# A change to a kernel

A Trainium2 kernel in raw Bass. Each change is traced through the code before it is run; then its result is given, and at the end why.

## The inputs

From the reference program:

~~~python
D_MODEL = 2048
BATCH = 1
SEQ = 256
DEPTH = 1
DEC_BATCH = 8
DEC_SEQ = 1
PAST_LEN = 2048
PAGE_SIZE = 128
HEAD_DIM = 128
MIX_WIDTH = D_MODEL
NSA_WIDTH = MIX_WIDTH // 2
GDN_WIDTH = MIX_WIDTH - NSA_WIDTH
NSA_HEADS = NSA_WIDTH // HEAD_DIM
NSA_KV_HEADS = max(1, NSA_HEADS // 4)
NSA_GROUP = NSA_HEADS // NSA_KV_HEADS
KV_WIDTH = NSA_KV_HEADS * HEAD_DIM
CMP_BLOCK = 32
SEL_BLOCK = 64
CMP_PER_SEL = SEL_BLOCK // CMP_BLOCK
SEL_TOPN = 16
WINDOW = 512
NSA_Q_BLOCK = 64
CMP_HIDDEN = HEAD_DIM
GDN_HEADS = GDN_WIDTH // HEAD_DIM
CONV_WIDTH = 4
GDN_CHUNK = 64
PEER_HEADS = 8
PEER_NKEYS = 128
PEER_N_EXPERTS = PEER_NKEYS * PEER_NKEYS
PEER_QDIM = 256
PEER_TOPK = 16
PEER_BLOCK = 128
NORM_EPS = 1e-6
NEG_INF = -1e30
FORCE_SCORE = 1e4
IN_SPLITS = (NSA_WIDTH, 2 * KV_WIDTH, 2 * KV_WIDTH, 2 * KV_WIDTH, 3 * NSA_HEADS,
             3 * GDN_WIDTH, GDN_WIDTH, GDN_HEADS, GDN_HEADS)
IN_COLS = sum(IN_SPLITS)
kernel_name = 'hybrid_nsa_gdn_peer_adaln_step'
~~~

The reference program's inputs, by name, type and shape:

~~~text
x_prompt: float32 [1, 256, 2048]
x_sample: float32 [8, 1, 2048]
cache_cmp_kv: float32 [1, 160, 128, 2, 2, 128]
cache_sel_kv: float32 [1, 160, 128, 2, 2, 128]
state_win_kv: float32 [1, 8, 512, 2, 2, 128]
state_conv: float32 [1, 8, 3, 3072]
state_gdn: float32 [1, 8, 8, 128, 128]
page_table: int32 [8, 16]
c_prompt: float32 [1, 2048]
c_sample: float32 [8, 2048]
w_ada: float32 [1, 2048, 12288]
b_ada: float32 [1, 12288]
norm_mix: float32 [1, 2048]
norm_ffn: float32 [1, 2048]
w_in: float32 [1, 2048, 6696]
cmp_pe: float32 [1, 2, 32, 128]
cmp_w1: float32 [1, 2, 32, 128, 128]
cmp_b1: float32 [1, 2, 128]
cmp_w2: float32 [1, 2, 128, 128]
conv_w: float32 [1, 4, 3072]
gdn_a_log: float32 [1, 8]
gdn_dt_bias: float32 [1, 8]
gdn_norm: float32 [1, 128]
w_out: float32 [1, 2048, 2048]
peer_wq: float32 [1, 2048, 2048]
peer_keys: float32 [1, 2, 128, 128]
peer_u: float32 [1, 16384, 2048]
peer_v: float32 [1, 16384, 2048]
final_norm: float32 [2048]
~~~

## The kernel

This version passes the check below. Parts that the changes do not touch are left out, as marked.

~~~python
from contextlib import ExitStack
import numpy as np
import concourse.bass as bass
from concourse import mybir
from concourse.alu_op_type import AluOpType as ALU
F32 = mybir.dt.float32
I32 = mybir.dt.int32
U32 = mybir.dt.uint32
ACT = mybir.ActivationFunctionType
AX = mybir.AxisListType.X
P = 128
D = 2048
KD = D // P
T = 256
NT = T // P
NB = 8
TC = T + NB
# ... lines 18 to 37 left out
B_Q, B_CK, B_CV, B_SK, B_SV, B_WK, B_WV, B_GQ, B_GK, B_GV, B_Z, NBLK = 0, 8, 10, 12, 14, 16, 18, 20, 28, 36, 44, 52
# ... lines 39 to 42 left out
TOPK = 16
SLOTS = HEADS * TOPK
SLOT = 4096
RING = 4
# ... lines 47 to 63 left out
LATE = """
# ... lines 65 to 67 left out
    pt_part dve_steps item_used samp_consts ranked samp_ready scmp_mm samp_top
    samp_exp pc_ready kt_T kt_used imp_mm picked_mm samp_p samp_pT
    samp_folded samp_mixed samp_pt_act vnew_mm vnew_moved pv_mm pv_used pv_moved
    keys_in keys_T x1_ready keys_ready rows_out rows_mm keyscores keyscore_mm
# ... lines 72 to 76 left out
    rest_in0 rest_in1 rest_moved rest_sum rest_used third_T third_moved third_square
    third_squares third_sum
""".split()
def layer_program(nc, io, outs):
    ctx = ExitStack()
    with ctx:
        sb = lambda name, shape, dt=F32: ctx.enter_context(nc.sbuf_tensor("sb_" + name, shape, dt))
        made = {}
        def sem(name):
            if name not in made:
                made[name] = sem(CLEARED[LATE.index(name)]) if name in LATE else ctx.enter_context(nc.semaphore(name))
            return made[name]
        ring = sb("ring", [P, RING, SLOT])
        xT = sb("xT", [P, KD * TC])
        hT = sb("hT", [P, KD * TC])
        pT = sb("pT", [P, NBLK * TC])
        work = sb("work", [P, 7168])
# ... lines 94 to 110 left out
        v3 = lambda t, off, a, b: t[:, off:off + a * b].rearrange("p (a b) -> p a b", b=b)
        v4 = lambda t, off, a, b, c: t[:, off:off + a * b * c].rearrange("p (a b c) -> p a b c", b=b, c=c)
        xT3, hT3, pT3 = v3(xT, 0, KD, TC), v3(hT, 0, KD, TC), v3(pT, 0, NBLK, TC)
# ... lines 114 to 131 left out
        w1 = pT[:, 0:2 * SLOT]
# ... lines 133 to 135 left out
        crow = work[:, 1536:1536 + D]
        xrow = work[:, 3584:3584 + D]
        xrow2 = hT[:, D:2 * D]
        xrow_s = hT[0:NB, 0:D]
        bias_rows = pT[:, 2 * SLOT:2 * SLOT + 2 * HD]
        full = [sem(f"slot_full{j}") for j in range(RING)]
# ... lines 142 to 144 left out
        def step(eng, s, ins, by=1):
# ... lines 146 to 148 left out
        def mark(s, ins, by=1):
# ... lines 150 to 156 left out
        USERS.update({in_seq(m): ("proj_sum", 8 + 2 * m + 2) for m in range(IN_ITEMS + QKV_ITEMS)})
        seq_full = lambda i: 16 * (i // RING + 1)
        ada_banks = lambda g: (2, 3) if g in (0, 2) else (4, 5)
        def bank(i):
            return ps[:, i, :]
        def slot_free(sp, i):
            if i >= RING:
                used, count = USERS[i - RING]
                sp.wait_ge(sem(used), count)
        def load_ada(sp, n):
# ... lines 167 to 169 left out
            sp.dma_start(ring[:, i % RING, :].rearrange("p (k n) -> p k n", k=4),
                         io["w_ada"][0].rearrange("(k p) n -> p k n", p=P)[:, 4 * kq:4 * kq + 4, 1024 * g:1024 * g + 1024]).then_inc(full[i % RING], 16)
        def pe_ada(pe, n):
            g, kq = divmod(n, 4)
            i = ada_seq(n)
            pe.wait_ge(full[i % RING], seq_full(i))
            if kq == 0 and g >= 2:
                pe.wait_ge(sem("modrow_moved"), 2 * (g - 1) if g < 4 else 2 * g)
            w = ring[:, i % RING, :].rearrange("p (k n) -> p k n", k=4)
# ... lines 179 to 200 left out
        def sp_mods(sp):
            sp.dma_start(pagesb[:], io["page_table"].rearrange("(a b) c -> a (b c)", a=1)).then_inc(sem("pages_in"), 16)
            for n in range(ADA_FIRST):
                load_ada(sp, n)
        def act_setup(act):
            act.dma_start(prow[0:96, 0:P], io["b_ada"][0].rearrange("(a p) -> a p", p=P)).then_inc(sem("params_in"), 16)
            act.dma_start(prow[0:96, P:2 * P], io["conv_w"][0].rearrange("i (a p) -> (i a) p", p=P)).then_inc(sem("params_in"), 16)
            for i, name in enumerate(("norm_mix", "norm_ffn")):
                act.dma_start(prow[16 * i:16 * i + 16, 2 * P:3 * P], io[name][0].rearrange("(a p) -> a p", p=P)).then_inc(sem("params_in"), 16)
            act.dma_start(prow[32:48, 2 * P:3 * P], io["final_norm"].rearrange("(a p) -> a p", p=P)).then_inc(sem("params_in"), 16)
            act.dma_start(prow[48:49, 2 * P:3 * P], io["gdn_norm"]).then_inc(sem("params_in"), 16)
            act.dma_start(prow[49:51, 2 * P:3 * P], io["cmp_b1"][0]).then_inc(sem("params_in"), 16)
            act.dma_start(prow[51:115, 2 * P:3 * P], io["cmp_pe"][0].rearrange("s l d -> (s l) d")).then_inc(sem("params_in"), 16)
            act.dma_start(crow[0:1, :], io["c_prompt"]).then_inc(sem("cond_in"), 16)
            act.dma_start(crow[1:9, :], io["c_sample"]).then_inc(sem("cond_in"), 16)
            xp = io["x_prompt"][0].rearrange("(t p) d -> t p d", p=P)
            act.dma_start(xrow, xp[0]).then_inc(sem("x_in"), 16)
            act.dma_start(xrow2, xp[1]).then_inc(sem("x2_in"), 16)
            act.dma_start(xrow_s, io["x_sample"].rearrange("b t d -> (b t) d")).then_inc(sem("xs_in"), 16)
            for s in range(2):
                act.dma_start(w1[:, s * SLOT:(s + 1) * SLOT].rearrange("p (l e) -> p l e", e=HD),
                              io["cmp_w1"][0, s].rearrange("l d e -> d l e")).then_inc(sem("w1_in"), 16)
# ... lines 223 to 280 left out
        def pe_mods(pe):
# ... lines 282 to 291 left out
            for q in range(4):
                pe_norm(pe, 1, q, hT3)
# ... lines 294 to 310 left out
        def dve_x(dve, t):
            rows = (P, P, NB)[t]
            for k4 in range(KD // 4):
                n = 4 * t + k4
                dve.wait_ge(sem("x_blocks"), n + 1)
                dve.tensor_copy(xT3[:, 4 * k4:4 * k4 + 4, t * P:t * P + rows],
# ... lines 317 to 333 left out
        full_base = [192] * RING
# ... lines 335 to 339 left out
        def act_norm(act, n, squares, x_ready, m_shift, bk=0):
            for q in range(4):
                x_ready(act, q)
                act.activation(squares[:, 4 * q:4 * q + 4, :], xT3[:, 4 * q:4 * q + 4, :], ACT.Square).then_inc(sem("squares"), 1)
            act.wait_ge(sem("square_sum"), n)
            act.activation(rstd, bank(bk)[:, 0:TC], ACT.Sqrt, bias=eps_col, scale=1.0 / D).then_inc(sem("root"), 1)
            for k in range(KD):
                act.wait_ge(sem("h_scaled"), KD * (n - 1) + k + 1)
                act.activation(hT3[:, k, 0:T], hT3[:, k, 0:T], ACT.Identity, bias=mod3[:, m_shift + k, 0:1]).then_inc(sem("h_prompt"), 1)
# ... lines 349 to 354 left out
        def dve_norm(dve, n, normT, m_shift, m_scale):
# ... lines 356 to 360 left out
            step(dve, c, dve.tensor_tensor(hT3[:, :, T:TC], xT3[:, :, T:TC], rstd[:, T:TC].unsqueeze(1).to_broadcast([P, KD, NB]), ALU.mult))
            step(dve, c, dve.tensor_tensor(hT3[:, :, T:TC], hT3[:, :, T:TC], scl3[:, :, 1:9], ALU.mult))
            dve.tensor_tensor(hT3[:, :, T:TC], hT3[:, :, T:TC], mod3[:, m_shift:m_shift + KD, 1:9], ALU.add).then_inc(sem("h_sample"), 1)
            for k in range(KD):
                dve.scalar_tensor_tensor(hT3[:, k, 0:T], xT3[:, k, 0:T], scl3[:, k, 0:1], rstd[:, 0:T], ALU.mult, ALU.mult
# ... lines 366 to 370 left out
        def item_src(w, first):
            return w.rearrange("(k p) n -> p k n", p=P)[:, :, bass.ds(first, 256)]
        def pe_item(pe, slot, full_n, n, rhs3):
            pe.wait_ge(full[slot], full_n)
            for c in range(2):
                pe.wait_ge(sem("proj_moved"), n + (c + 1))
                for k in range(KD):
                    mm = pe.matmul(bank(c)[:, 0:TC], ring[:, slot, k * 256 + c * P:k * 256 + (c + 1) * P], rhs3[:, k, :],
                                   start=k == 0, stop=k == KD - 1)
                mm.then_inc(sem("proj_sum"), 1)
        def pe_project(pe, G0, n0, items, rhs3, base=full_base):
            item = lambda slot, full_n, n: pe_item(pe, slot, full_n, n, rhs3)
            rounds = items // RING
            with pe.Fori(0, rounds) as i:
                for j in range(RING):
                    G = G0 + j
                    item(G % RING, i * 16 + (base[G % RING] + 16 * (G // RING + 1)), i * 8 + (n0 + 2 * j))
            for m in range(rounds * RING, items):
                G = G0 + m
                item(G % RING, base[G % RING] + 16 * (G // RING + 1), n0 + 2 * m)
        w_in = io["w_in"][0]
        G_IN, G_QKV = 0, 16
        G_NEXT = 26
        def load_in(sp, m):
# ... lines 395 to 397 left out
            sp.dma_start(ring[:, i % RING, :].rearrange("p (k n) -> p k n", k=KD), item_src(w_in, first)).then_inc(full[i % RING], 16)
# ... lines 399 to 409 left out
        def act_in(act):
            act_norm(act, 1, hT3, lambda a, q: a.wait_ge(sem("x_moved"), 12), M_SH1)
# ... lines 412 to 417 left out
        def pe_in(pe):
            pe.sem_inc(sem("proj_sum"), 8)
            pe.wait_ge(sem("wsm_in"), 32)
            for k in range(KD):
                h_ready(pe, 1, k)
                mm = pe.matmul(bank(2)[0:40, 0:TC], wsm[:, k * 40:(k + 1) * 40], hT3[:, k, :], start=k == 0, stop=k == KD - 1)
            mm.then_inc(sem("gates_fm"), 1)
            for m in range(IN_ITEMS):
                i = in_seq(m)
                pe_item(pe, i % RING, seq_full(i), 2 * m, hT3)
# ... lines 428 to 437 left out
            pe_project(pe, G_QKV, 32, 10, hT3)
        def dve_in(dve):
# ... lines 440 to 442 left out
            dve.sem_inc(sem("proj_moved"), 2)
            dve_norm(dve, 1, norm1T, M_SH1, M_SC1)
            for m in range(IN_ITEMS):
                for half in range(2):
                    dve.wait_ge(sem("proj_sum"), 8 + 2 * m + half + 1)
# ... lines 448 to 463 left out
        mix3 = hT3
# ... lines 465 to 479 left out
        def sp_delta(sp):
            sp.wait_ge(sem("proj_sum"), 8 + 52)
            for i in range(2):
                j = (G_NEXT + i) % RING
                sp.dma_start(ring[:, j, :].rearrange("p (a e) -> p a e", e=HD),
                             io["state_gdn"][0, 4 * i:4 * i + 4].rearrange("b h d e -> d (b h) e")).then_inc(full[j], 16)
        def act_early(act):
            act.wait_ge(sem("x_moved"), 12)
            act.wait_ge(sem("mod_part"), 1)
            act.dma_start(srows, io["state_conv"][0].rearrange("b i c -> (b i) c")).then_inc(sem("state_in"), 16)
            act.dma_start(decay_in[:, 0:8], io["gdn_a_log"].to_broadcast([P, 8])).then_inc(sem("decay_in"), 16)
            act.dma_start(decay_in[:, 8:16], io["gdn_dt_bias"].to_broadcast([P, 8])).then_inc(sem("decay_in"), 16)
# ... lines 492 to 530 left out
        def act_conv(act):
# ... lines 532 to 538 left out
            for n in range(20):
                act.wait_ge(sem("proj_sum"), 8 + 32 + n + 1)
# ... lines 541 to 551 left out
        def act_delta_gates(act):
            act.wait_ge(sem("conv_silu"), 24)
            act.wait_ge(sem("csilu"), 1)
            act.wait_ge(sem("proj_sum"), 8 + 52)
            for q in range(4):
                act.activation(hT3[:, 4 * q:4 * q + 4, :], qkv3[:, 4 * q:4 * q + 4, :], ACT.Square).then_inc(sem("qk_squares"), 1)
# ... lines 558 to 566 left out
        def pe_delta_norm(pe):
            for b in range(16):
                if b % 4 == 0:
                    pe.wait_ge(sem("qk_squares"), b // 4 + 1)
                mm = pe.matmul(bank(0)[0:16, 0:TC], unit16[:, b, :], hT3[:, b, :], start=b == 0, stop=b == 15)
# ... lines 572 to 725 left out
        def dve_chunk(dve, j):
# ... lines 727 to 740 left out
            dve.sem_inc(sem("am_ready"), 1)
# ... lines 742 to 752 left out
            dve.sem_inc(sem("qg_ready"), 1)
# ... lines 754 to 780 left out
            dve.sem_inc(sem("vn_used"), 1)
# ... lines 782 to 786 left out
        def pool_delta(pool):
# ... lines 788 to 790 left out
            pool.dma_start(outs["conv_s"][0, :, 0:2], io["state_conv"][0, :, 1:3]).then_inc(sem("conv_copied"), 16)
# ... lines 792 to 805 left out
        state_slot = [(G_NEXT + i) % RING for i in range(2)]
        def dve_step(dve):
# ... lines 808 to 834 left out
            for q in range(17):
# ... lines 836 to 840 left out
                if q >= 1:
# ... lines 842 to 844 left out
                    s = ring[:, state_slot[g // 8], (g % 8) * 512:(g % 8 + 1) * 512]
# ... lines 846 to 855 left out
        def pe_step(pe):
# ... lines 857 to 861 left out
            for p in range(64):
                if p % 32 == 0:
                    pe.wait_ge(full[state_slot[p // 32]], full_base[state_slot[p // 32]] + 16 * ((G_NEXT + p // 32) // RING + 1))
                g, t4 = p % 4, p // 4
                mm = pe.matmul(bank(4 + t4 // 4)[32 * g:32 * g + 32, (t4 % 4) * P:(t4 % 4 + 1) * P], W(2 * p, 32),
                               ring[:, state_slot[p // 32], (p % 32) * P:(p % 32 + 1) * P], start=True, stop=True)
# ... lines 868 to 893 left out
        def act_step(act):
# ... lines 895 to 902 left out
            for p in range(32, 64):
                s = ring[:, state_slot[1], (p - 32) * P:(p - 31) * P]
# ... lines 905 to 910 left out
        def pool_step(pool):
            pool.wait_ge(sem("step_ks"), 1)
            pool.wait_ge(sem("egb_ready"), 1)
            s = ring[:, state_slot[0], :].rearrange("p (a e) -> p a e", e=HD)
            pool.tensor_tensor(s, s, B2(egb[:, 0:32], HD), ALU.mult).then_inc(sem("decayed"), 1)
            for i in range(2):
                pool.wait_ge(sem("outer_added"), 8 * (i + 1))
                pool.dma_start(outs["gdn_s"][0, 4 * i:4 * i + 4].rearrange("b h d e -> d (b h) e"),
                               ring[:, state_slot[i], :].rearrange("p (a e) -> p a e", e=HD)).then_inc(sem("states_out"), 16)
        out_sems.update(states_out=32)
        def leave(eng, left):
            eng.drain()
            eng.sem_inc(sem(left), 1)
            eng.wait_ge(sem("phase_open"), 1)
            eng.drain()
        def pool_clear(pool):
# ... lines 927 to 931 left out
            pool.sem_inc(sem("phase_open"), 1)
# ... lines 933 to 935 left out
        def old(n):
            r = pT[:, dead[0]:dead[0] + n]
# ... lines 938 to 949 left out
        def full_at(eng, G):
            eng.wait_ge(full[G % RING], full_base[G % RING] + 16 * (G // RING + 1))
# ... lines 952 to 963 left out
        def pool_att(pool):
            for b in range(NB):
                pool.dma_start(outs["win_s"][0, b, 0:WIN - 1].rearrange("(a w) s h d -> a (w s h d)", a=7),
                               io["state_win_kv"][0, b, 1:WIN].rearrange("(a w) s h d -> a (w s h d)", a=7)).then_inc(sem("win_copied"), 16)
# ... lines 968 to 976 left out
        def sp_w1(sp):
            for s in range(2):
                sp.wait_ge(sem("proj_sum"), 8 + 52)
                sp.dma_start(ring[:, (G_W1 + s) % RING, :].rearrange("p (l e) -> p l e", e=HD),
                             io["cmp_w1"][0, s].rearrange("l d e -> d l e")).then_inc(full[(G_W1 + s) % RING], 16)
        def sp_w2(sp):
            sp.wait_ge(sem("delta_mixed"), 1)
            sp.dma_start(w2b.rearrange("p (s d) -> p s d", s=2), io["cmp_w2"][0].rearrange("s e d -> e s d")).then_inc(sem("w2b_in"), 16)
        def pe_kv(pe):
# ... lines 986 to 997 left out
            for s in range(2):
                full_at(pe, G_W1 + s)
                for l4 in range(CMP // 4):
                    for g in range(4):
                        l = 4 * l4 + g
                        mm = pe.matmul(bank(4)[32 * g:32 * g + 16, s * P:(s + 1) * P], cmpk[:, (s * CMP + l) * 16:(s * CMP + l + 1) * 16],
                                       ring[:, (G_W1 + s) % RING, l * HD:(l + 1) * HD], start=l4 == 0, stop=l4 == CMP // 4 - 1)
# ... lines 1005 to 1139 left out
        def sp_states_stored(sp):
            sp.wait_ge(sem("states_out"), 32)
            sp.sem_inc(sem("states_done"), 1)
# ... lines 1143 to 1150 left out
        qpad, wdist, endist = pT[:, 0:PAIRS * 68], pT[0:ROWS, 1088:1600], pT[0:ROWS, 1600:1664]
        tri = pT[0:PAIRS, 1664:1664 + NSEL * NSEL].rearrange("p (a b) -> p a b", b=NSEL)
        third_slot = pT[:, 2816:2816 + D]
        beats = work[0:PAIRS, 0:NSEL * NSEL].rearrange("p (a b) -> p a b", b=NSEL)
        sdist3, PTs3, PTw3 = pT3[0:ROWS, 20:36, 0:P], pT3[:, 20:36, 0:96], pT3[:, 36:40, 0:96]
        unfold = [pT3[:, 40 + h, 0:96] for h in range(KVH)]
        pvs = [pT3[:, 42 + 2 * i:44 + 2 * i, 0:P] for i in range(2)]
        pvw = v3(work, 4608, 2 * NB, P)
        nslope, sgate = cols("nslope", 1)[0:ROWS], cols("sgate", 3)[0:ROWS]
        stop_, stotal = cols("stop", 3)[0:ROWS], cols("stotal", 3)[0:ROWS]
        s33, rank1, rank2 = (cols(n, NSEL)[0:PAIRS] for n in ("s33", "rank1", "rank2"))
        sbias = cols("sbias", NSEL)[0:ROWS]
        new_k = cols("new_k", 4 * NB)
        new_q = v3(unit16.rearrange("p a b -> p (a b)"), P, HEADS, NB)
        mix_s = params[:, 0:KD * NB + 24]
        mix_s3 = v3(mix_s, 0, KD, NB)
        G_OUT = G_NEXT + 4
# ... lines 1168 to 1175 stand in the diff
        paged = lambda i: 4 <= i < 20 or 24 <= i < N_HALVES
        half_count = lambda i: sum(128 if paged(k) else 16 for k in range(i % 3, i + 1, 3))
        ACT_PAGES = (1, 3, 5, 7)
        def half_free(eng, i):
            if i >= 3:
                eng.wait_ge(sem("item_used"), i - 2)
        def page_of(i, pp):
            if i < 20:
                q, pair_ = divmod(i - 4, 4)
                return (2 * pair_ + pp // 4) * PAGES + 4 * q + pp % 4
            return (i - 24) // 2 * PAGES + (i % 2) * 8 + pp
        def load_pages(eng, i, pages):
            half_free(eng, i)
            for pp in pages:
                page = eng.value_load(pagesb[0:1, page_of(i, pp):page_of(i, pp) + 1], min_val=0, max_val=NPHYS - 1)
                eng.dma_start(half_slot[i % 3][:, pp * 256:(pp + 1) * 256],
                              io["cache_sel_kv"][0, bass.ds(page, 1), :, 0 if i < 20 else 1].rearrange("a t h d -> (a t) (h d)")
                              ).then_inc(half_in[i % 3], 16)
        def sp_samp(sp):
            win = io["state_win_kv"][0].rearrange("b (t p) s h d -> p (b t) s (h d)", p=P)
# ... lines 1196 to 1204 left out
            for k in range(N_THIRD):
                i = N_HALVES + k
                half_free(sp, i)
                sp.dma_start(half_slot[i % 3], io["w_out" if k < KD else "peer_wq"][0, (k % KD) * P:(k % KD + 1) * P, :]).then_inc(half_in[i % 3], 16)
# ... lines 1209 to 1226 left out
        def dve_samp_consts(dve):
# ... lines 1228 to 1247 left out
            dve.tensor_copy(mix_s3[:, 8:16, :], mix3[:, 8:16, T:TC]).then_inc(sem("samp_ready"), 1)
# ... lines 1249 to 1368 left out
        def act_samp_rest(act):
            for i in range(2):
# ... lines 1371 to 1373 left out
                if i == 0:
                    act.wait_ge(sem("third_square"), 1)
                    act.activation(rstd_s, bank(7)[:, 0:NB], ACT.Sqrt, bias=eps_col, scale=1.0 / D).then_inc(sem("root"), 1)
# ... lines 1377 to 1398 left out
        def pe_samp(pe):
# ... lines 1400 to 1416 left out
            def turn(n):
# ... lines 1418 to 1425 left out
                if n % 4 == 3:
                    pe.wait_ge(sem("kt_T"), n + 1)
                    pe.sem_inc(sem("item_used"), 1)
            turn(0)
            for n in range(80):
# ... lines 1431 to 1445 left out
                if p == PAIRS - 1:
                    pe.wait_ge(sem("kt_used"), n + 1)
                    pe.sem_inc(sem("chunk_mm"), 1)
# ... lines 1449 to 1463 left out
        def pe_samp_values(pe):
# ... lines 1465 to 1469 left out
            def values(n):
# ... lines 1471 to 1484 left out
                if sel_ or b % 2 == 1:
                    pe.wait_ge(sem("pv_mm"), n + 1)
                    pe.sem_inc(sem("item_used"), 1)
# ... lines 1488 to 1503 left out
            pe.sem_inc(sem("samp_folded"), 1)
        def pe_samp_rest(pe):
            for half_ in range(2):
                pe.wait_ge(sem("h_ready_s" if half_ else "samp_mixed"), 1)
                for k in range(KD):
# ... lines 1509 to 1514 left out
                    if k == KD - 1:
                        pe.wait_ge(sem("item_used"), i + 1)
                        pe.sem_inc(sem("third_sum"), 1)
# ... lines 1518 to 1536 left out
                if n % 4 == 3:
                    yield
            pe.wait_ge(sem("own_ready"), 1)
            pe.wait_ge(sem("rows_out"), len(quads))
            for q in range(4):
                if q >= 2:
                    pe.wait_ge(sem("h2_wide"), q - 1)
                pe.matmul(bank(2 + q % 2), own_row, h2s[:, 512 * q:512 * q + 512], start=True, stop=True).then_inc(sem("h2_spread"), 1)
            yield
            pe.wait_ge(sem("found_ready"), 1)
            for i in range(2):
                mm = pe.matmul(bank(5)[:, 256 + i * HEADS:256 + (i + 1) * HEADS], slot_rows[:, i].rearrange("p b k -> p (b k)"), own_head, start=True, stop=True)
            mm.then_inc(sem("experts_T"), 1)
        norm_at = {2: (0, P, v3(work, 512, KD, P), work[:, 0:144], work[:, 144:272], 2),
                   3: (P, P, v3(work, 4608, KD, P), work[:, 6656:6800], work[:, 6800:6928], 5)}
# ... lines 1552 to 1558 stand in the diff
            for q in quarters:
                act.wait_ge(sem("x1_ready"), 4 * (n - 2) + q + 1)
                act.activation(squares[:, 4 * q:4 * q + 4, :], xT3[:, 4 * q:4 * q + 4, lo:lo + w], ACT.Square).then_inc(sem("squares"), 1)
        def norm_shift(act, n):
            lo, w, squares, scl_, rstd_, bk = norm_at[n]
            act.wait_ge(sem("square_sum"), n)
            act.activation(rstd_, bank(bk)[:, 0:w], ACT.Sqrt, bias=eps_col, scale=1.0 / D).then_inc(sem("root"), 1)
            for k in range(KD):
                act.wait_ge(sem("h_scaled"), KD * (n - 1) + k + 1)
                act.activation(hT3[:, k, lo:lo + P], hT3[:, k, lo:lo + P], ACT.Identity, bias=mod3[:, M_SH2 + k, 0:1]).then_inc(sem("h_prompt"), 1)
        def norm_sum(pe, n, q):
            lo, w, squares, scl_, rstd_, bk = norm_at[n]
            pe.wait_ge(sem("squares"), 4 * (n - 1) + q + 1)
            for k in range(4 * q, 4 * q + 4):
                mm = pe.matmul(bank(bk)[:, 0:w], ones[:], squares[:, k, :], start=k == 0, stop=k == KD - 1)
            if q == 3:
                mm.then_inc(sem("square_sum"), 1)
        def norm_scale(dve, n):
            c = sem("norm_steps")
            lo, w, squares, scl_, rstd_, bk = norm_at[n]
            s3 = v3(scl_, 0, KD, 9)
            step(dve, c, dve.scalar_tensor_tensor(s3, mod3[:, M_SC2:M_SC2 + KD, :], 1.0, norm2T.unsqueeze(2).to_broadcast([P, KD, 9]), ALU.add, ALU.mult))
            dve.wait_ge(sem("root"), n)
            step(dve, c, dve.reciprocal(rstd_, rstd_))
            for k in range(KD):
                dve.scalar_tensor_tensor(hT3[:, k, lo:lo + P], xT3[:, k, lo:lo + P], s3[:, k, 0:1], rstd_[:, 0:P], ALU.mult, ALU.mult
                                         ).then_inc(sem("h_scaled"), 1)
        def sp_out(sp):
            for m in range(8):
                if m in (2, 3):
                    sp.wait_ge(sem("hpart_sum"), 1)
                elif m >= 4:
# ... lines 1591 to 1598 stand in the diff
                if m >= 4:
                    sp.wait_ge(sem("rest_used"), m - 3)
                elif m < 2:
                    sp.wait_ge(sem("page_T"), CMP_PAGES)
                else:
                    sp.wait_ge(sem("hid_sum"), 2 * NB)
                if m < KD:
                    sp.dma_start(rest_slot[m % 4], io["w_out"][0, m * P:(m + 1) * P, :]).then_inc(rest_in[m % 4], 16)
                else:
                    half, k2 = divmod(m - KD, KD // 2)
                    sp.dma_start(rest_slot[m % 4].rearrange("p (k n) -> p k n", k=2), wq_[:, 2 * k2:2 * k2 + 2, 1024 * half:1024 * half + 1024]
                                 ).then_inc(rest_in[m % 4], 16)
        def pe_out(pe):
            pe.wait_ge(sem("o_moved"), N_ATT)
            for m in range(8):
                pe.wait_ge(full[wo_slot(m)], wo_full(m))
                for c in range(2):
                    pe.wait_ge(sem("proj_moved"), 52 + 2 * m + c + 1)
                    for k in range(KD):
                        mm = pe.matmul(bank(c)[:, 0:P], ring[:, wo_slot(m), k * 256 + c * P:k * 256 + (c + 1) * P], mix3[:, k, 0:P],
                                       start=k == 0, stop=k == KD - 1)
                    mm.then_inc(sem("proj_sum"), 1)
# ... lines 1621 to 1628 left out
        def dve_out(dve):
            for k in range(KD):
                dve.wait_ge(sem("proj_sum"), 8 + 52 + k + 1)
                dve.scalar_tensor_tensor(xT3[:, k, 0:P], bank(k % 2)[:, 0:P], mod3[:, M_G1 + k, 0:1], xT3[:, k, 0:P], ALU.mult, ALU.add
                                         ).then_inc(sem("proj_moved"), 1)
                if k % 4 == 3:
                    dve.wait_ge(sem("proj_moved"), 2 + 52 + k + 1)
                    dve.sem_inc(sem("x1_ready"), 1)
            norm_scale(dve, 2)
        def act_out(act):
            act.wait_ge(sem("o_mm_att"), N_ATT)
            act.dma_start(keyrow, io["peer_keys"][0].rearrange("a k d -> k a d")).then_inc(sem("keys_in"), 16)
# ... lines 1641 to 1648 left out
        h2w = pT[:, 0:D]
        h2s, g2s, x1s = cvR[0:NB, :], work[0:NB, 2600:2600 + D], work[0:NB, 4700:4700 + D]
        g2B, fnB = hT[:, 0:D], hT[:, D:2 * D]
        third_rows, square_s, rstd_s = pT[:, 2176:2688], pT[:, 2688:2696], pT[:, 2696:2704]
        third_new, third_sq = v3(pT, 2048, KD, NB), v3(pT, 4864, KD, NB)
        scl_s = v3(pT, 4992, KD, NB)
# ... lines 1655 to 1666 left out
        qT = lambda h, half: pT[:, 4096 + P * (2 * (h % 4) + half):4096 + P * (2 * (h % 4) + half) + P]
        qT0 = lambda h, half: work[:, 4992 + 256 * (h % 2) + P * half:4992 + 256 * (h % 2) + P * half + P]
        own_row = pT[0:NB, 5120:5120 + P]
        qp = pT[:, 0:2 * 512 + 64]
        qp_own = lambda half: qp[:, half * 512:half * 512 + 576].rearrange("p (h c) -> p h c", c=72)[:, :, 0:8]
        iota16, own_mask, esum = cols("iota16", TOPK), cols("own_mask", 32), cols("esum", HEADS)
        eid, egate = dist[:, 0:NT * SLOTS], dist[:, NT * SLOTS:2 * NT * SLOTS]
        eid_rows = unit16.rearrange("p a b -> p (a b)")[:, 0:SLOTS]
# ... lines 1675 to 1685 left out
        quads = [(hT3, 0, q, h2r[0]) for q in range(4)] + [(xT3, 0, q, x1r[0]) for q in range(4)]
        quads += [(hT3, 1, q, h2r[1]) for q in range(4)] + [(xT3, 1, q, x1r[1]) for q in range(4)]
        quads += [(mix_s3, None, q, R3(h2s)) for q in range(4)] + [(xT3[:, :, T:TC], None, q, R3(x1s)) for q in range(4)]
        quads += [(mod3[:, M_G2:M_G2 + KD, 1:9], None, q, R3(g2s)) for q in range(4)]
        def rows_T(pe, n):
            src, t, q, dst = quads[n]
            r, lo = (P, t * P) if t is not None else (NB, 0)
            if n >= 2:
                pe.wait_ge(sem("rows_out"), n - 1)
# ... lines 1695 to 1697 left out
        def rows_moved(act, n):
# ... lines 1699 to 1701 left out
            act.activation(dst[:, 4 * q:4 * q + 4, :], R3(bank(6 + n % 2))[0:r], ACT.Copy).then_inc(sem("rows_out"), 1)
        SEQ = (0, 1, NT)
        place = SEQ.index
        ENTRIES = [("u", 0, n) for n in range(SLOTS)] + [("v", 0, n) for n in range(P)]
        ENTRIES += [("u", 1, n) for n in range(SLOTS)] + [("v", 1, n) for n in range(P)]
# ... lines 1707 to 1709 left out
        rbuf = [ring[:, j // 2, (j % 2) * D:(j % 2 + 1) * D] for j in range(NBUF)]
# ... lines 1711 to 1718 left out
        wcol = lambda G, j: xT3[:, 8 * (G % 2) + j // 4, 32 * (j % 4):32 * (j % 4) + 32]
# ... lines 1720 to 1723 left out
            else:
                pe.wait_ge(sem("rest_moved"), 4 + h // 2 + 1)
            if i >= 2:
                pe.wait_ge(sem("keyscores"), i - 1)
            out = bank(2 + 2 * (h % 2)) if t == 0 else bank(5 - h % 2)
            for half in range(2):
                mm = pe.matmul(out[:, half * P:(half + 1) * P], (qT0 if t == 0 else qT)(h, half), keysT[half][:], start=True, stop=True)
            mm.then_inc(sem("keyscore_mm"), 1)
        def act_scores(act, t, h):
            i = HEADS * t + h
            act.wait_ge(sem("keyscore_mm"), i + 1)
            if i >= 2:
                act.wait_ge(sem("halves_done"), i - 1)
            out = bank(2 + 2 * (h % 2)) if t == 0 else bank(5 - h % 2)
            act.activation(ks0[h % 2], v3(out, 0, 2, P), ACT.Copy).then_inc(sem("keyscores"), 1)
# ... lines 1739 to 1751 stand in the diff
                        pe_scores(pe, 0, h - 1)
                    if h < 4:
                        rows_T(pe, 2 * h + c)
            pe_scores(pe, 0, HEADS - 1)
        def act_queries(act):
            for h in range(HEADS):
                for c in range(2):
                    act.wait_ge(sem("proj_sum"), 8 + 68 + 2 * h + c + 1)
                    act.activation(qT0(h, c), bank(c)[:, 0:P], ACT.Copy).then_inc(sem("proj_moved"), 1)
                    if c == 0 and h:
                        act_scores(act, 0, h - 1)
                    if h < 4:
                        rows_moved(act, 2 * h + c)
            act_scores(act, 0, HEADS - 1)
        def act_exp(act, t):
# ... lines 1767 to 1769 left out
        def dve_head(dve, r, t, h, src):
# ... lines 1771 to 1784 left out
            if t < NT:
                dve.sem_inc(sem("halves_done"), 1)
# ... lines 1787 to 1809 left out
            dve.tensor_copy(I32v(eid[:, t * SLOTS + h * TOPK:t * SLOTS + (h + 1) * TOPK]), eid_rows[:, mine]).then_inc(sem("experts_ready"), 1)
        def dve_differences(dve, t):
            c = sem("dve_steps")
            r, nh = (P, HEADS) if t < NT else (ROWS, 1)
            dve.wait_ge(c, n_static[c])
            step(dve, c, dve.tensor_copy(esum[0:r, 0:nh], bestv[t][0:r, 0:nh, 0]))
            dve.tensor_tensor(bestv[t][0:r], bestv[t][0:r], B2(esum[0:r, 0:nh], TOPK), ALU.subtract).then_inc(sem("top_diff"), 1)
        def dve_gates(dve, t):
            c = sem("dve_steps")
            r, nh = (P, HEADS) if t < NT else (ROWS, 1)
            dve.wait_ge(sem("best_exp"), t + 1)
            step(dve, c, dve.tensor_reduce(esum[0:r, 0:nh], bestv[t][0:r], AX, ALU.add))
            step(dve, c, dve.reciprocal(esum[0:r, 0:nh], esum[0:r, 0:nh]))
            out = egate[:, t * SLOTS:(t + 1) * SLOTS].rearrange("p (h k) -> p h k", k=TOPK) if t < NT else found_s[:, 1:2]
            step(dve, c, dve.tensor_tensor(out, bestv[t][0:r], B2(esum[0:r, 0:nh], TOPK), ALU.mult))
        def dve_queries(dve):
            dve.wait_ge(sem("peer_consts"), 4)
# ... lines 1827 to 1832 stand in the diff
            for n in range(n0, n1):
                rows, here, count = rows_at("u", t, n)
                if n == 0:
                    if t < NT:
                        dve.wait_ge(sem("rows_out"), 8 * t + 4)
                    else:
                        dve.wait_ge(sem("h2_wide"), 4)
                dve.wait_ge(here, count)
                dve.scalar_tensor_tensor(R3(rows), R3(rows), 1.0, h2r[t] if t < NT else R3(h2w), ALU.mult, ALU.mult,
                                         accum_out=(dots if t < NT else dots_s)[:, n:n + 1]).then_inc(sem("dot"), 1)
        def dve_ids(dve, t):
            dve.wait_ge(sem("ids_T"), t + 1)
            dve.tensor_copy(I32v(eidT[t]), bank(4)[:, 0:P]).then_inc(sem("ids_ready"), 1)
        def dve_weights(dve, t):
            dve.wait_ge(sem("gelu"), place(t) + 1)
            dve.tensor_tensor(weight, dots, egate[:, t * SLOTS:(t + 1) * SLOTS], ALU.mult).then_inc(sem("weighted"), 1)
        def dve_rest(dve):
            c = sem("dve_steps")
            for k in range(KD):
                if k % 4 == 0:
                    dve.wait_ge(sem("rest_sum"), k // 4 + 1)
                mv = dve.scalar_tensor_tensor(xT3[:, k, P:T], bank(rest_bank[k // 4])[:, (k % 4) * P:(k % 4 + 1) * P], mod3[:, M_G1 + k, 0:1],
                                              xT3[:, k, P:T], ALU.mult, ALU.add)
                if k % 4 == 3:
                    mv.then_inc(sem("rest_moved"), 1)
                    dve.wait_ge(sem("rest_moved"), k // 4 + 1)
                    dve.sem_inc(sem("x1_ready"), 1)
# ... lines 1860 to 1863 left out
            dve.sem_inc(sem("ids_here"), 1)
# ... lines 1865 to 1867 left out
        def dve_samp_rest(dve):
# ... lines 1869 to 1874 left out
            dve.sem_inc(sem("own_ready"), 1)
            dve.memset(qp, 0.0).then_inc(sem("qp_clear"), 1)
            four = lambda ap: ap.rearrange("p (q i) c -> p q i c", i=4)
            xs = xT3[:, :, T:TC]
# ... lines 1879 to 1898 left out
            dve.sem_inc(sem("found_ready"), 1)
            dve.wait_ge(sem("experts_T"), 1)
            step(dve, c, dve.tensor_copy(I32v(eid_s), bank(5)[:, 256:256 + HEADS]))
            dve.tensor_copy(egate_s, bank(5)[:, 256 + HEADS:256 + 2 * HEADS]).then_inc(sem("experts_s"), 1)
            dve.wait_ge(sem("experts_s"), 1)
        def dve_add(dve, t):
            c = sem("dve_steps")
            x_, g_ = (x1r[t], R3(g2B)) if t < NT else (R3(x1s), R3(g2s))
            o = orow(t)
            dve.wait_ge(sem("rows_whole"), G_OF[t, 3 if t < NT else 0] + 1)
            step(dve, c, dve.tensor_tensor(o, o, g_, ALU.mult))
            dve.tensor_tensor(x_, x_, o, ALU.add).then_inc(sem("x2_ready"), 1)
        def dve_scale(dve, t):
            c, r = sem("dve_steps"), rows_of[t]
            x_ = x1r[t] if t < NT else R3(x1s)
            dve.wait_ge(sem("y_root"), place(t) + 1)
            step(dve, c, dve.reciprocal(yroot[0:r, t:t + 1], yroot[0:r, t:t + 1]))
            dve.scalar_tensor_tensor(x_, x_, yroot[0:r, t:t + 1], R3(fnB)[0:r], ALU.mult, ALU.mult).then_inc(sem("y_ready"), 1)
# ... lines 1917 to 1926 stand in the diff
            next(samp)
            dve.wait_ge(sem("spread"), 8)
            dve_add(dve, 0)
            dve_dots(dve, 1, 0, 4)
            dve_scale(dve, 0)
            at_dot = 4
            for upto_dot in SAMP_DOTS:
                dve_dots(dve, 1, at_dot, upto_dot)
                at_dot = upto_dot
                next(samp, None)
            dve_dots(dve, 1, at_dot, SLOTS)
            dve_weights(dve, 1)
            dve_samp_rest(dve)
            dve_dots(dve, NT, 0, HEADS)
            dve.wait_ge(sem("gelu"), 3)
# ... lines 1942 to 1948 left out
        def act_rest(act):
# ... lines 1950 to 1955 left out
            for m in range(KD):
# ... lines 1957 to 1959 left out
                if k2 == KD // 2 - 1:
                    for j in range(2):
                        act.wait_ge(sem("rest_sum"), 4 + 2 * half + j + 1)
                        act.activation(R3(pT[:, 4096 + 512 * j:4608 + 512 * j]), R3(bank(rest_bank[2 * half + j])), ACT.Copy).then_inc(sem("rest_moved"), 1)
# ... lines 1964 to 1980 left out
        def pe_rest(pe):
            for k in range(KD):
                pe.wait_ge(rest_in[k % 4], rest_base[k % 4] + 16 * (k // 4 + 1))
# ... lines 1984 to 1992 left out
                if k == KD - 1:
                    pe.wait_ge(sem("rest_used"), KD)
                    pe.sem_inc(sem("rest_sum"), 1)
# ... lines 1996 to 1999 left out
            for m in range(KD):
                half, k2 = divmod(m, KD // 2)
                i = KD + m
                pe.wait_ge(rest_in[i % 4], rest_base[i % 4] + 16 * (i // 4 + 1))
                banks = rest_bank[2 * half:2 * half + 2]
                if k2 == 0:
                    if half == 0:
                        pe.wait_ge(sem("rest_moved"), 4)
                    else:
                        pe.wait_ge(sem("rows_out"), 16)
                    for bk in banks:
                        pe.matmul(bank(bk), cvR[NC:NC + 1, 0:P], cvR[NC:NC + 1, 0:512], start=True, stop=False)
                for j in range(2):
# ... lines 2013 to 2015 left out
                    for b in range(8):
                        mm = pe.matmul(bank(banks[b // 4])[:, (b % 4) * P:(b % 4 + 1) * P], rest_slot[i % 4][:, 1024 * j + b * P:1024 * j + (b + 1) * P],
                                       hT3[:, k, P:T], start=False, stop=k == KD - 1 and b % 4 == 3)
# ... lines 2019 to 2021 left out
                if k2 == KD // 2 - 1:
                    pe.wait_ge(sem("rest_used"), i + 1)
                    pe.sem_inc(sem("rest_sum"), 1)
# ... lines 2025 to 2029 left out
                    pe_scores(pe, 1, k2)
                yield
            for h in range(4, HEADS):
                pe_scores(pe, 1, h)
                yield
            for q in range(8):
                pe.wait_ge(sem("spread_diag"), 4 * q + 4)
                if q >= 2:
                    pe.wait_ge(sem("spread"), q - 1)
                for i in range(4):
                    mm = pe.matmul(bank(6 + q % 2)[:, i * P:(i + 1) * P], ones[:], diag[:, i, :], start=True, stop=True)
                mm.then_inc(sem("spread_mm"), 1)
                yield
            pe.wait_ge(sem("keyscores"), 2 * HEADS)
# ... lines 2044 to 2050 stand in the diff
            l0 = sum(p_.shape[1] for p_ in w1_places[:n_])
            for s_ in range(2):
                a, z = max(l0, CMP * s_), min(l0 + place_.shape[1], CMP * s_ + CMP)
                if a < z:
# ... lines 2055 to 2061 stand in the diff
            page = eng.value_load(pagesb[0:1, n:n + 1], min_val=0, max_val=NPHYS - 1)
            eng.dma_start(cmp_slot[i % RING][:, pp * 512:(pp + 1) * 512],
                          io["cache_cmp_kv"][0, bass.ds(page, 1)].rearrange("a t s h d -> (a t) (s h d)")).then_inc(full[i % RING], 16)
        def sp_cmp(sp):
            sp.wait_ge(sem("pages_in"), 16)
            sp.wait_ge(sem("samp_ready"), 1)
            sp.wait_ge(sem("proj_sum"), 8 + 84)
            sp.wait_ge(sem("rows_out"), 8)
            sp.wait_ge(sem("keyscore_mm"), HEADS)
# ... lines 2071 to 2078 stand in the diff
                        load_cmp(sp, n)
                    sp.dma_start(w2.rearrange("p (s d) -> p s d", s=2), io["cmp_w2"][0].rearrange("s e d -> e s d")).then_inc(sem("w1_back"), 16)
            for i in range(4, CMP_PAGES // 2):
                sp.wait_ge(sem("page_T"), 2 * i - 6)
                load_cmp(sp, 2 * i)
        def pe_cmp(pe):
            def page_turn(n):
                i, pp = divmod(n, 2)
                if pp == 0:
                    pe.wait_ge(full[i % RING], cmp_base[i % RING] + 32 * (i // RING + 1))
                if n >= 2:
                    pe.wait_ge(sem("page_moved"), n - 1)
                for c in range(4):
                    mm = pe.transpose(bank(n % 2)[:, c * P:(c + 1) * P], cmp_slot[i % RING][:, pp * 512 + c * P:pp * 512 + (c + 1) * P], ident[:])
                mm.then_inc(sem("page_T"), 1)
            def hidden(b):
                if b == 0:
                    pe.wait_ge(sem("w1_back"), 16 * (len(w1_parts) + 1))
                pe.wait_ge(sem("page_moved"), PAGES * (b + 1))
                for s in range(2):
# ... lines 2099 to 2102 left out
                    mm.then_inc(sem("hid_sum"), 1)
# ... lines 2104 to 2121 left out
        def act_cmp(act):
            def gelus(b):
                for s in range(2):
                    act.wait_ge(sem("hid_sum"), 2 * b + s + 1)
# ... lines 2126 to 2132 left out
            act.wait_ge(sem("samp_ready"), 1)
# ... lines 2134 to 2147 left out
        def act_window(act):
            def gelu(t):
                act.wait_ge(sem("dot"), (SLOTS, 2 * SLOTS, 2 * SLOTS + HEADS)[place(t)])
# ... lines 2151 to 2176 left out
            def final_root(t):
# ... lines 2178 to 2181 left out
                act.activation(yroot[0:r, t:t + 1], sumsq[0:r, t:t + 1], ACT.Sqrt, bias=eps_col[0:r], scale=1.0 / D).then_inc(sem("y_root"), 1)
# ... lines 2183 to 2225 left out
        def pe_token(pe, t, n):
# ... lines 2227 to 2241 left out
            if j == last:
                pe.wait_ge(sem("v_used"), done_of(E_OF["v", t, n]))
                pe.sem_inc(sem("summed"), 1)
# ... lines 2245 to 2266 left out
                pe_token(pe, 1, n)
                if n in SAMP_AT:
                    next(rest, None)
            for _ in rest:
                pass
            for h in range(HEADS):
                pe_token(pe, NT, h)
        def pool_peer(pool):
            c = sem("peer_consts")
            step(pool, c, pool.iota(iota16, [[1, TOPK]], base=0, channel_multiplier=0, allow_small_or_imprecise_dtypes=True))
            step(pool, c, pool.memset(own_mask, 1.0))
            step(pool, c, pool.affine_select(out=own_mask, in_=own_mask, compare_op=ALU.is_ge, fill=0.0, base=0,
                                             pattern=[[-TOPK, 32]], channel_multiplier=1))
            step(pool, c, pool.affine_select(out=own_mask, in_=own_mask, compare_op=ALU.is_ge, fill=0.0, base=TOPK - 1,
                                             pattern=[[TOPK, 32]], channel_multiplier=-1))
# ... lines 2282 to 2296 stand in the diff
                if kind == "u":
                    if t == 0 and n % TOPK == 0:
                        pool.wait_ge(sem("experts_ready"), n // TOPK + 1)
                    elif t == NT and n == 0:
                        pool.wait_ge(sem("experts_s"), 1)
                    elif t == 1 and n == 0:
                        pool.wait_ge(sem("experts_ready"), 2 * HEADS)
                    index = I32v(eid[:, t * SLOTS + n:t * SLOTS + n + 1]) if t < NT else I32v(eid_s[:, n:n + 1])
                else:
                    if t < NT and n == 0:
                        pool.wait_ge(sem("ids_ready"), t + 1)
                    index = I32v(eidT[t][:, n:n + 1]) if t < NT else I32v(eid_s[:, n:n + 1])
                pool.indirect_dma_start(rbuf[e % NBUF], None, io["peer_u" if kind == "u" else "peer_v"][0], bass.IndirectOffsetOnAxis(index, 0)
                                        ).then_inc(row_in[e % NBUF], 16)
# ... lines 2311 to 2359 left out
_INS = ["x_prompt", "x_sample", "cache_cmp_kv", "cache_sel_kv", "state_win_kv", "state_conv",
# ... lines 2361 to 2363 left out
        "peer_wq", "peer_keys", "peer_u", "peer_v", "final_norm"]
# ... lines 2365 to 2378 left out
def kernel(**inputs):
# ... lines 2380 to 2382 left out
    arrays, io, outs = {}, {}, {}
    for name in _INS:
        a = np.ascontiguousarray(inputs[name])
        arrays[f"in_{name}_dram"] = a
        io[name] = nc.dram_tensor(f"in_{name}_dram", a.shape, mybir.dt.from_np(a.dtype), kind="ExternalInput").ap()
    for name, shape in _OUTS:
        outs[name] = nc.dram_tensor(f"out_{name}_dram", shape, F32, kind="ExternalOutput").ap()
    layer_program(nc, io, outs)
    r = run_bass_kernel_spmd(nc, [arrays], core_ids=[0])
    return tuple(r.results[0][f"out_{name}_dram"] for name, _ in _OUTS)
~~~

## The check

Each version is built for the chip and then run in the instruction-level simulator with its race detector on. The run must end, and the outputs must be finite and agree with the reference within bounds. A version can fail by a data race, a semaphore race, a deadlock, NaN or inf, wrong values, a read of memory that it has not written, or a refusal by the build. The simulator fills memory that was never written with NaN and refuses most reads of bytes that still belong to an earlier tile.

## Change 1, to the kernel above

~~~diff
--- before.py
+++ after.py
@@ -1168,8 +1168,9 @@
         items_before = lambda j: full_base[j] + 16 * len(range(j, G_OUT, RING))
         wo_slot = lambda m: (G_OUT + m) % RING
         wo_full = lambda m: items_before(wo_slot(m)) + 16 * (m // RING + 1)
-        wq_slot = lambda h: (G_OUT + h % 2) % RING
-        wq_full = lambda h: items_before(wq_slot(h)) + 32 + 16 * (h // 2 + 1)
+        wq_tile = [ring[:, 3, :], pT[:, 0:SLOT]]
+        wq_sem = [full[3], sem("rest_in0")]
+        wq_full = lambda h: (items_before(3) + 32, 0)[h % 2] + 16 * (h // 2 + 1)
         half_slot = [ring[:, 3, 0:D], ring[:, 3, D:2 * D], third_slot]
         half_in = [sem(f"half_in{j}") for j in range(3)]
         N_HALVES, N_THIRD = 40, 2 * KD
@@ -1552,7 +1553,7 @@
         keyrow, keysT = v3(work, 4608, 2, P), [upto, above]
         rest_slot = [ring[:, 3, 0:D], ring[:, 3, D:2 * D], pT[:, 0:D], pT[:, D:2 * D]]
         rest_in = [sem("rest_in0"), sem("rest_in1"), full[0], full[1]]
-        rest_base = [0, 0, items_before(0) + 32 + 512, items_before(1) + 32 + 512]
+        rest_base = [64, 0, items_before(0) + 32 + 512, items_before(1) + 32 + 512]
         rest_bank = (2, 3, 6, 7)
         def norm_squares(act, n, quarters=range(4)):
             lo, w, squares, scl_, rstd_, bk = norm_at[n]
@@ -1591,8 +1592,11 @@
                     sp.wait_ge(sem("proj_sum"), 8 + 52 + 2 * (m - 3))
                 sp.dma_start(ring[:, wo_slot(m), :].rearrange("p (k n) -> p k n", k=KD), item_src(io["w_out"][0], 256 * m)).then_inc(full[wo_slot(m)], 16)
             for h in range(HEADS):
-                sp.wait_ge(sem("proj_sum"), 8 + 52 + 2 * (4 + h + 1) if h < 2 else 8 + 68 + 2 * (h - 1))
-                sp.dma_start(ring[:, wq_slot(h), :].rearrange("p (k n) -> p k n", k=KD), item_src(io["peer_wq"][0], 256 * h)).then_inc(full[wq_slot(h)], 16)
+                if h == 1:
+                    sp.wait_ge(sem("samp_ready"), 1)
+                else:
+                    sp.wait_ge(sem("proj_sum"), 8 + 52 + 2 * (5 + 1) if h == 0 else 8 + 68 + 2 * (h - 1))
+                sp.dma_start(wq_tile[h % 2].rearrange("p (k n) -> p k n", k=KD), item_src(io["peer_wq"][0], 256 * h)).then_inc(wq_sem[h % 2], 16)
         def sp_rest(sp):
             wq_ = io["peer_wq"][0].rearrange("(k p) n -> p k n", p=P)
             for m in range(2 * KD):
@@ -1739,13 +1743,13 @@
         def pe_queries(pe):
             pe.wait_ge(sem("keys_ready"), 1)
             for h in range(HEADS):
-                pe.wait_ge(full[wq_slot(h)], wq_full(h))
+                pe.wait_ge(wq_sem[h % 2], wq_full(h))
                 for c in range(2):
                     pe.wait_ge(sem("proj_moved"), 68 + 2 * h + c + 1)
                     for k in range(KD):
                         if h == 0 and c == 0:
                             pe.wait_ge(sem("h_prompt"), KD + k + 1)
-                        mm = pe.matmul(bank(c)[:, 0:P], ring[:, wq_slot(h), k * 256 + c * P:k * 256 + (c + 1) * P], hT3[:, k, 0:P],
+                        mm = pe.matmul(bank(c)[:, 0:P], wq_tile[h % 2][:, k * 256 + c * P:k * 256 + (c + 1) * P], hT3[:, k, 0:P],
                                        start=k == 0, stop=k == KD - 1)
                     mm.then_inc(sem("proj_sum"), 1)
                     if c == 0 and h:
@@ -1827,6 +1831,8 @@
             for h in range(HEADS):
                 dve.wait_ge(sem("keyscores"), h + 1)
                 dve_head(dve, P, 0, h, [ks0[h % 2][:, half] for half in range(2)])
+                if h:
+                    dve_dots(dve, 0, 2 * h - 2, 2 * h)
             dve.sem_inc(sem("ids_here"), 1)
             dve_differences(dve, 0)
         def dve_dots(dve, t, n0, n1):
@@ -1917,10 +1923,9 @@
         def dve_window(dve):
             c = sem("dve_steps")
             dve_ids(dve, 0)
-            dve_dots(dve, 0, 0, 4)
+            dve_dots(dve, 0, 14, 18)
             dve_gates(dve, 0)
-            dve.sem_inc(sem("work_clear"), 1)
-            dve_dots(dve, 0, 4, SLOTS)
+            dve_dots(dve, 0, 18, SLOTS)
             dve_weights(dve, 0)
             dve_rest(dve)
             samp = dve_samp(dve)
@@ -2044,7 +2049,7 @@
             pe_ids(pe, 1)
         XTs = [pT3[:, 20:52, P:2 * P], v3(pT, 0, CMP, P)]
         XTw = [XTs[0].rearrange("p l (h n) -> p h n l", h=KVH), pT[:, 0:SLOT].rearrange("p (l h n) -> p h n l", h=KVH, n=NC)]
-        w1_places = [v3(pT, SLOT, 9, P), hT3[:, :, 0:P], v3(work, 4608, 20, P), v3(work, D, 4, P), v3(work, 0, 15, P)]
+        w1_places = [v3(pT, SLOT, 9, P), hT3[:, :, 0:P], v3(work, 4608, 20, P), v3(work, D, 4, P), xT3[:, 0:15, 0:P]]
         w1_at = [place_[:, j, :] for place_ in w1_places for j in range(place_.shape[1])]
         w1_parts = []
         for n_, place_ in enumerate(w1_places):
@@ -2055,7 +2060,7 @@
                     w1_parts.append((place_[:, a - l0:z - l0, :], s_, a - CMP * s_, z - CMP * s_))
         hid, w2 = [levels[:, 0:P], levels[:, P:2 * P]], levels[:, 2 * P:2 * P + 2 * HD]
         cmp_slot = [ring[:, 3, 1024 * j:1024 * j + 1024] for j in range(RING)]
-        cmp_base = [items_before(j) + 32 + (64 if j >= 2 else 0) for j in range(RING)]
+        cmp_base = [items_before(j) + 32 + (0, 0, 0, 64)[j] for j in range(RING)]
         CMP_PAGES = NB * PAGES
         def load_cmp(eng, n):
             i, pp = divmod(n, 2)
@@ -2071,8 +2076,6 @@
             for n in range(4):
                 load_cmp(sp, n)
             for n_, (to, s, l0, l1) in enumerate(w1_parts):
-                if n_ == len(w1_parts) - 1:
-                    sp.wait_ge(sem("work_clear"), 1)
                 sp.dma_start(to, io["cmp_w1"][0, s, l0:l1].rearrange("l d e -> d l e")).then_inc(sem("w1_back"), 16)
                 if n_ == 1:
                     for n in range(4, 8):
@@ -2282,15 +2285,13 @@
         def pool_gather(pool):
             pool.wait_ge(sem("proj_sum"), 8 + 68)
             for e, (kind, t, n) in enumerate(ENTRIES):
-                if e == 4:
-                    pool.wait_ge(sem("proj_sum"), 8 + 84)
                 if (kind, t, n) == ("u", 1, 14):
                     pool.wait_ge(sem("y_ready"), 1)
                     pool.dma_start(outs["y_prompt"][0, 0:P, :].rearrange("p (a b) -> p a b", b=P), x1r[0]).then_inc(sem("y_out"), 16)
                 if (kind, t, n) == ("u", 1, 24):
                     pool_samp_late(pool)
-                if e == 40:
-                    pool.wait_ge(sem("rows_out"), 8)
+                if e == SLOTS + 2:
+                    pool.wait_ge(sem("hid_sum"), 2 * NB)
                     pool.memset(xT3[:, :, 0:P], 0.0).then_inc(sem("pad_clear"), 1)
                 if e >= NBUF:
                     pool.wait_ge(sem("dot" if ENTRIES[e - NBUF][0] == "u" else "v_used"), done_of(e - NBUF))
~~~

### Trace

1. The diff, hunk by hunk.
 - `wq_slot` becomes `wq_tile = [ring[:, 3, :], pT[:, 0:SLOT]]`, with semaphores `full[3]` and `rest_in0`, and a new `wq_full`.
 - `rest_base[0]` goes from 0 to 64.
 - `sp_out`: peer_wq items go to `wq_tile`. h == 1 waits on `samp_ready`.
 - `pe_queries` reads `wq_tile` and waits on `wq_sem`.
 - `dve_queries` adds `dve_dots(dve, 0, 2h-2, 2h)` for h ≥ 1.
 - `dve_window`: dots 14..18, then 18..SLOTS. The `work_clear` increment is removed.
 - `w1_places[4]` moves from work 0..15·128 to `xT3[:, 0:15, 0:P]`.
 - `cmp_base` changes its added terms to (0, 0, 0, 64).
 - `sp_cmp` drops the `work_clear` wait.
 - `pool_gather` drops the e == 4 wait. The memset of xT3 moves from e == 40 to e == SLOTS + 2 and waits on `hid_sum` 16.

2. Slot numbers. G_NEXT = 26, so G_OUT = 30 and `wo_slot(m) = (30+m)%4` = 2,3,0,1,2,3,0,1. The old `wq_slot` was 2 for even h and 3 for odd h. Eight w_out items give each slot 32. The old queries added 64 to slots 2 and 3, which matches `64 if j >= 2`. Now only even h uses full[3], four items, 64. The new `cmp_base` (0, 0, 0, 64) agrees.

3. `wq_full`: h = 0 gives items_before(3)+32+16, h = 2 gives +32, h = 6 gives +64. For h = 1,3,5,7 it gives 16, 32, 48, 64 on `rest_in0`. `rest_base[0]` = 64 agrees. Does anything else count on `rest_in0`? It stands in LATE, so `sem()` maps it to a cleared name. The clear occurs at `phase_open`, before the late phase. Its printed uses are `rest_in[0]` and now `wq_sem[1]`. `rest_base` for full[0] and full[1] is untouched (+32+512), as slots 0 and 1 hold no wq item.

4. Is full[2] used elsewhere with the old base? `rest_in` uses full[0] and full[1]. `cmp_base[2]` is corrected, and `cmp_slot` lies wholly in ring slot 3. The row buffers use `row_in`. No other use is printed.

5. Slot 3 for h = 0. It was last read by w_out item m = 5 (slots 2,3,0,1,2,3). The wait is proj_sum ≥ 8+52+2·6 = 72, which is item 5 complete. Item h = 2 waits 76+2 = 78: queries h = 0 done. h = 4 waits 82 and h = 6 waits 86. Each of these is h−2 complete. Odd h = 3 waits 76+4 = 80: query 1 done, and it alone reads pT[0:4096]. The counts hold.

6. Is pT[:, 0:4096] free at h = 1, after `samp_ready`? Old users there: `qpad` 0..1088, `wdist`, `endist`, `tri` 1664.., and `third_slot` = pT[:, 2816:4864]. `third_slot` is `half_slot[2]`, loaded by `sp_samp`. pT also holds sdist3 blocks 20.. at 264 each, from 5280 up. When do these live? `sp_samp` loads half slots in ring slot 3 (`half_slot[0]`, `[1]`), and those share with `wo_slot` 3. The passing code shares them, so there the sample loads must already be ordered after `sp_out`'s; the halves in `third_slot` are issued later. The `samp_ready` increment sits in `dve_samp_consts`, whose printed end copies `mix_s3` from `mix3`. Then `sp_cmp` waits for `samp_ready` before loading cmp_w1 into `v3(pT, SLOT, 9, P)`, and the load of XTw into pT[:, 0:SLOT] follows from the page turns.

7. What does `samp_ready` protect? It is a DVE increment after sample constants. Does `dve_samp_consts` write qpad, wdist and the like in pT 0..2704? These constants would have to live from there to the sample phase, yet the passing compression writes XTw over pT[:, 0:SLOT] and `rest_slot[2:4]` over pT[0:4096]. In the passing code the compression pages begin after the queries, so pT[0:4096] is scratch in that interval. If the routine writes there, the new item follows it. Are mix reads or attention reads of that pT range earlier? `pe_out` begins after `o_moved` N_ATT and h = 1 issues on SP after h = 0, which has proj_sum ≥ 72, so attention is over. Act's `act_cmp` also waits `samp_ready`, then writes XTs: does it write pT[0:4096] during the queries? Pages load only after proj_sum 92 in `sp_cmp`, which is every query done. `page_moved` follows `page_T`, so XTw writes follow.

8. Other users of pT: the `old(n)` temporaries lie above pT[0:4096]. The h2w, qp and third tensors come later.

9. Does the ring offer gather space? `rbuf[j]` is ring[:, j//2, half], with ring slot 3 used by cmp, so NBUF is 6, slots 0, 1 and 2. The gather waits proj_sum ≥ 8+68 = 76: all w_out items done, so slots 0, 1 and 2 have been read. e = 4 and 5 used slot 2, which old even queries held until 92. Slot 2 is now free, and the removed wait closes. The odd h tile is in pT.

10. Dots in `dve_queries`. At h = 1, dots 0 and 1 wait for row_in. Gather n needs `experts_ready` n//16+1: n = 0..13 needs 1, given by head 0. h = 7 gives dots 12, 13; the following call starts at 14, so the cover is complete. n == 0 waits rows_out ≥ 8·0+4 = 4. Could this deadlock? rows_out comes from `rows_moved` 0..3 on Act at h = 0, 1. Act at h = 1, c = 0 runs `act_scores(0)`, which waits keyscore_mm 1; PE gives that at h = 1. rows_moved 2 and 3 come after h = 1 items. `halves_done` for i = 2 needs head 0 done, which precedes dots 0. With rows_out 4 reached before `act_scores(0, 1)` (Act at h = 2, c = 0), no cycle appears there.

11. `rows_T` quads 0..3 are hT3 (h2), writing h2r[0]. So rows_out 4 is enough for `h2r[0]`; x1 is quads 4..7.

12. Writes of `dots` and `R3(rows)`: does `dots` share memory with something live in the queries? Its location is left out. `dve_dots` in the passing code began after `dve_differences`, at `dve_window`. Old dots 0..3 ran before `work_clear`. The location of h2r[0] is written in the query phase by `rows_moved` already.
 DVE step counts: `dve_head` waits by counts on dve_steps; `dve_dots` increments only `dot`, so `n_static` is unaffected.

13. `SLOTS`-ordered increments: dot count equals n+1 in order, unchanged. Gather e = 6 waits dot ≥ 1. Formerly gathers could wait only on later dots; now they run earlier.

14. `w1_places[4]` on `xT3[:, 0:15, 0:P]`. Parts: 9+16+20+4+15 = 64, total 2·CMP, last place at l0 = 49. The DMA is now ungated. Who reads or writes xT3[:, k, 0:P]? `quads` 4..7 transpose x1 from xT3 with t = 0, and SP waits rows_out ≥ 8: all eight moved, so PE's reads are done. The squares read xT3 earlier. hT3[:, :, 0:P] is similarly replaced and rests on queries done at 92. `dve_add` uses x1r[0], outside by name.

15. After the load, xT3 is read by `hidden(b)` and then zeroed by Pool for `wcol` use: xT3[:, 8(G%2)+j//4, 32(j%4)..]. The memset now waits `hid_sum` ≥ 2·NB = 16, the last hidden product of all pages. That closes the write after read. It comes at e = 130, while the v entries begin at e = 128.

16. Could this deadlock? Pool at e = 130 waits for hid_sum 16, which needs PE's `pe_cmp` complete, SP loads and Act moves. Does PE in the compression wait for something after gathers? Act's `gelu(0)` waits dot 128: this needs u gathers e ≤ 127, issued before 130. Gather e = 128, 129 need dot of 122, 123, also reachable. cmp page loads for all 64 pages are on SP and possibly Act; from n = 8 on even n are on SP, odd on another queue, plausibly Act in `act_cmp`. Pool issues none in the printed lines. PE's `pe_cmp` is ahead of `pe_ids(0)` or tokens? The DVE runs `dve_ids(0)` first in `dve_window`, waiting ids_T 1, so PE must emit ids before, and PE's ids need `ids_here` and experts_ready, which need Pool only for the gathers up to e = 13. `rest_slot` m < 2 waits page_T CMP_PAGES and m ≥ 2 hid_sum 16, so the rest is behind compression. DVE reaches `dve_rest` only after weights, so compression does not need it. No cycle appears.

17. pad_clear's reader: the first writer of wcol in Act's token diagonal needs pad_clear, and v tokens depend on e ≥ 128. Gathers 128 and 129 fill two buffers before the memset; nobody holds buffers that Pool needs before 130.

18. `work_clear` removed on both ends. The old last place at work[0:1920] conflicted with DVE head scratch there; the xT3 place does not. work[D:D+512] and work[4608:7168] places were never gated by it. But the early `dve_dots` might lie with scratch in work: only the last old part waited, after dots 0..3 and gates, which suggests scratch there was read until then; `dots` itself is live past it.

19. Legality. `pT[:, 0:SLOT].rearrange` is a 4096-wide view, 16·256. Matmul operands are SBUF fp32. `xT3[:, 0:15, 0:P]` slices as a 3-D AP with row step 264, sliced again by `a - l0`. These are legal; dim 0 steps partitions.

20. Recheck of step 6 on `rest_in0` mixing. h = 7's increment completes before PE's query 7, and `sp_rest` m = 0 waits page_T 64, after proj_sum 92. Odd items are one at a time in flight: h = 3 issues after query 1 read 16. No mixed count arises. `rest_in0` being cleared: SP passes the phase wait before `sp_out`, and `rest_in0` is a LATE name; the clear's list is left out, and `samp_ready` is LATE too.

21. Weighing. Counts agree on full[3], rest_in0 and cmp_base; freed slot 2 and the xT3 place are ordered. The riskiest access is the h = 1 load into pT[0:4096] during `pe_out`; the `samp_ready` wait and the proj_sum 72 wait order it after attention. The unseen location of sample constants and `dots` leaves some doubt. The forecast is a pass.

Verdict before the run: it passes the check (chance of passing: 71 in 100).

### Result

The version passed the check. It also gave the right result on a Trainium2 chip.

## Why change 1 passed

A near version failed with a semaphore race:

~~~text
SemaphoreRace: PE (I-13244) waits for semaphore $101 slot_full1 >= 352, which can be met by SP (I-227) (incremented it to 352) and also by SP (I-231) (incremented it to 368): on hardware the wait may pass after either.
~~~

From that version to this one:

~~~diff
--- before.py
+++ after.py
@@ -1170,6 +1170,6 @@
         wo_full = lambda m: items_before(wo_slot(m)) + 16 * (m // RING + 1)
         wq_tile = [ring[:, 3, :], pT[:, 0:SLOT]]
-        wq_sem = [3, 1]
-        wq_full = lambda h: items_before(wq_sem[h % 2]) + 32 + 16 * (h // 2 + 1)
+        wq_sem = [full[3], sem("rest_in0")]
+        wq_full = lambda h: (items_before(3) + 32, 0)[h % 2] + 16 * (h // 2 + 1)
         half_slot = [ring[:, 3, 0:D], ring[:, 3, D:2 * D], third_slot]
         half_in = [sem(f"half_in{j}") for j in range(3)]
@@ -1554,5 +1554,5 @@
         rest_slot = [ring[:, 3, 0:D], ring[:, 3, D:2 * D], pT[:, 0:D], pT[:, D:2 * D]]
         rest_in = [sem("rest_in0"), sem("rest_in1"), full[0], full[1]]
-        rest_base = [0, 0, items_before(0) + 32 + 512, items_before(1) + 32 + 64 + 512]
+        rest_base = [64, 0, items_before(0) + 32 + 512, items_before(1) + 32 + 512]
         rest_bank = (2, 3, 6, 7)
         def norm_squares(act, n, quarters=range(4)):
@@ -1597,5 +1597,5 @@
                 else:
                     sp.wait_ge(sem("proj_sum"), 8 + 52 + 2 * (5 + 1) if h == 0 else 8 + 68 + 2 * (h - 1))
-                sp.dma_start(wq_tile[h % 2].rearrange("p (k n) -> p k n", k=KD), item_src(io["peer_wq"][0], 256 * h)).then_inc(full[wq_sem[h % 2]], 16)
+                sp.dma_start(wq_tile[h % 2].rearrange("p (k n) -> p k n", k=KD), item_src(io["peer_wq"][0], 256 * h)).then_inc(wq_sem[h % 2], 16)
         def sp_rest(sp):
             wq_ = io["peer_wq"][0].rearrange("(k p) n -> p k n", p=P)
@@ -1744,5 +1744,5 @@
             pe.wait_ge(sem("keys_ready"), 1)
             for h in range(HEADS):
-                pe.wait_ge(full[wq_sem[h % 2]], wq_full(h))
+                pe.wait_ge(wq_sem[h % 2], wq_full(h))
                 for c in range(2):
                     pe.wait_ge(sem("proj_moved"), 68 + 2 * h + c + 1)
@@ -2061,5 +2061,5 @@
         hid, w2 = [levels[:, 0:P], levels[:, P:2 * P]], levels[:, 2 * P:2 * P + 2 * HD]
         cmp_slot = [ring[:, 3, 1024 * j:1024 * j + 1024] for j in range(RING)]
-        cmp_base = [items_before(j) + 32 + (0, 64, 0, 64)[j] for j in range(RING)]
+        cmp_base = [items_before(j) + 32 + (0, 0, 0, 64)[j] for j in range(RING)]
         CMP_PAGES = NB * PAGES
         def load_cmp(eng, n):
~~~

The easiest place to break was the semaphore for the h = 1 `peer_wq` load.
`sp_out` gates that load on `samp_ready` and, in SP's order, on the h = 0 wait of `proj_sum` 72. That value means w_out items 0 to 5 are multiplied, so item 7 may still be in flight.

Item 7 lies in slot 1. By the code, `items_before(1)` is 192 + 16·8 = 320, and `wo_full(7)` is 352.
In the near version h = 1 also counted on `full[1]`, raising it to 368. The message says the wait for 352 can be met by I-227 or I-231. By these counts they are item 7 and h = 1. The checker's rule comes from this message. The Trainium skill's DMA page gives the chip's reason: two DMAs in flight on one semaphore can fill each other's count.

`wq_sem = [full[3], sem("rest_in0")]` prevents it. The odd loads count 16, 32, 48, 64 on `rest_in0`. h = 3 waits for `proj_sum` 80, when query 1 has already passed its 16, and h = 5 and h = 7 follow the same way. The first later load on `rest_in0` comes after `page_T`, behind `proj_sum` 92, and `rest_base` starts at 64.
Even loads stay on `full[3]`: 72 covers item 5, the last w_out item of slot 3. `cmp_base` adds 64 only there.

The trace in hindsight. The forecast was right. Steps 3, 5 and 20 decided it: separate counts on `rest_in0`, and each odd load issued after the previous one was consumed. The trace did not name item 7 as still in flight at h = 1.

Step 9, "held until 92": the last even query, h = 6, ends at `proj_sum` 90.
Step 13, "Formerly gathers could wait only on later dots": the `e >= NBUF` wait is unchanged, and e = 6 waited on the same dot.
Step 16, "all 64 pages", and step 20, "page_T 64": `NB * PAGES` is 8·16 = 128.
Step 20, "Recheck of step 6": `rest_in0` was counted in step 3; step 6 is about `pT`.

Steps 6, 7, 12 and 16 rested on left-out lines (`dve_samp_consts`, the place of `dots`, the PE order). Step 9 inferred NBUF. The pass settles their doubts for the simulator, and the chip run gave the right result.

To carry over. When a load moves to another buffer and is issued earlier, list every DMA still in flight on the semaphore it increments. Check that, for each earlier wait on it, the new load's increment is ordered after that wait or after the increments that it counted, and that later bases include the added increments.
